# A change to a kernel

A Trainium2 kernel in Tile. Each change is traced through the code before it is run; then its result is given, and at the end why.

## The inputs

From the reference program:

~~~python
D_MODEL = 1024
BATCH = 1
SEQ = 512
DEPTH = 1
CHUNK = 64
SSD_EXPAND = 2
SSD_INNER = SSD_EXPAND * D_MODEL
SSD_HEADDIM = 64
SSD_HEADS = SSD_INNER // SSD_HEADDIM
SSD_GROUPS = 4
SSD_STATE = 128
SSD_CONV = 4
SSD_XBC = SSD_INNER + 2 * SSD_GROUPS * SSD_STATE
SSD_CHUNK = CHUNK
ATT_HEADS = 16
ATT_HEADDIM = 64
ATT_LATENT = 256
IDX_HEADS = 8
IDX_HEADDIM = 64
TOPK_MAX = 256
Q_BLOCK = 128
REL_BUCKETS = 32
REL_MAX_DIST = 128
D_FF = 2816
FFN_CONV = 3
DN_ALPHA = (2.0 * DEPTH) ** 0.25
DN_BETA = (8.0 * DEPTH) ** -0.25
LN_EPS = 1e-5
kernel_name = "hybrid_ssd_dsa_gated_deepnorm_block"
~~~

The reference program's inputs, by name, type and shape:

~~~text
x: float32 [1, 512, 1024]
ln_in_g: float32 [1024]
ln_in_b: float32 [1024]
w_in: float32 [1, 1024, 9064]
ssd_conv_w: float32 [1, 4, 3072]
ssd_conv_b: float32 [1, 3072]
ssd_dt_bias: float32 [1, 32]
ssd_A_log: float32 [1, 32]
ssd_D: float32 [1, 32]
ssd_norm_g: float32 [1, 2048]
att_kv_norm_g: float32 [1, 256]
att_w_uk: float32 [1, 16, 256, 64]
att_w_uv: float32 [1, 16, 256, 64]
idx_k_norm_g: float32 [1, 64]
idx_k_norm_b: float32 [1, 64]
rel_bias: float32 [32, 16]
w_br_ssd: float32 [1, 2048, 1024]
w_br_att: float32 [1, 1024, 1024]
w_out: float32 [1, 1024, 1024]
ln1_g: float32 [1, 1024]
ln1_b: float32 [1, 1024]
ffn_w_up: float32 [1, 1024, 5632]
ffn_conv_w: float32 [1, 3, 5632]
ffn_conv_b: float32 [1, 5632]
ffn_w_down: float32 [1, 2816, 1024]
ln2_g: float32 [1, 1024]
ln2_b: float32 [1, 1024]
~~~

## The kernel

This version passes the check below.

~~~python
import math
from contextlib import contextmanager
import numpy as np
import concourse.bass as bass
from concourse import mybir
from concourse._compat import with_exitstack
F32 = mybir.dt.float32
F32R = mybir.dt.float32r
AF = mybir.ActivationFunctionType
OP = mybir.AluOpType
PSUM = bass.MemoryType.PSUM
DRAM = bass.MemoryType.DRAM
P = 128
T = 512
NT = T // P
D = 1024
KD = D // P
NG = 4
NH = 32
FF = 2816
KF = FF // P
AH = 16
NP = AH // 2
EPS = 1e-5
ALPHA = 2.0 ** 0.25
BIG = 1e30
TOPK = 128
UW = 384
ATT_GATES = 2
VECS = [("ln_in_g", KD), ("ln_in_b", KD), ("kv_g", 2), ("conv_w", 96), ("conv_b", 24), ("norm_g", 16),
        ("ln1_g", KD), ("ln1_b", KD), ("ffn_w", 132), ("ffn_b", 44)]
ROWS = [("dt_bias", NH), ("A_log", NH), ("idx_g", 64), ("idx_b", 64)]
def _offsets(parts):
    o, out = 0, {}
    for name, n in parts:
        out[name] = slice(o, o + n)
        o += n
    return out, o
def bcast(ap, n, parts=P):
    return bass.AP(tensor=ap.tensor, offset=ap.offset, ap=[[0, parts], [1, n]])
def tok(i):
    return slice(i * P, (i + 1) * P)
def half_of(h):
    return slice(h * T, (h + 1) * T)
@with_exitstack
def block_kernel(ctx, tc, A, out):
    nc = tc.nc
    E = ctx.enter_context
    cst = E(tc.tile_pool(name="cst", bufs=1))
    sml = E(tc.tile_pool(name="sml", bufs=2))
    wrw = E(tc.tile_pool(name="wrw", bufs=2))
    whl = E(tc.tile_pool(name="whl", bufs=3))
    dram = E(tc.tile_pool(name="dram", bufs=1, space=DRAM))
    ps_ = E(tc.tile_pool(name="ps", bufs=1, space=PSUM))
    wk = E(tc.tile_pool(name="wk", bufs=1, side="right"))
    BUFS = {"k4": 2, "g4": 2, "xs": 8, "v": 6, "y8": 2, "m2": 11, "xd": 4, "cv": 3, "e2": 2, "tn": 4, "to": 2}
    def wt(tag, shape, name, dtype=F32):
        return wk.tile(shape, dtype, name=name, tag=tag, bufs=BUFS[tag])
    spread = ["m2", "m2", "xd", "m2", "cv", "m2", "m2", "xd", "m2", "cv", "m2", "xd", "m2", "cv", "m2", "xd"]
    spr = [0]
    def w16(name):
        spr[0] += 1
        return wt(spread[spr[0] % 16], [P, T], name, F32R)
    def ct(shape, name, dtype=F32):
        return cst.tile(shape, dtype, name=name, tag=name)
    def st(shape, name):
        return sml.tile(shape, F32, name=name, tag=name)
    def ps(tag, bufs=1):
        return ps_.tile([P, T], F32, name="p" + tag, tag=tag, bufs=bufs)
    def acc_tile():
        return ps("acc", 3)
    def tr_tile():
        return ps("tr", 2)
    rot = [0]
    def any_tile(tags):
        rot[0] += 1
        return ps(tags[rot[0] % len(tags)])
    def v3(t, n=NT, m=P):
        return t[:, :n * m].rearrange("p (a b) -> p a b", a=n)
    def flat(t):
        return t.rearrange("p a b -> p (a b)")
    xt = []
    for i in range(NT):
        t = wt("k4" if i < 2 else "g4", [P, D], "x")
        nc.sync.dma_start(t, A["x"][tok(i)])
        xt.append(t)
    voff, vn = _offsets(VECS)
    pvec = ct([P, vn], "pvec")
    nc.sync.dma_start(pvec, A["pvec"])
    vec = {n: pvec[:, s] for n, s in voff.items()}
    ones = ct([P, P], "ones")
    nc.gpsimd.memset(ones, 1.0)
    ident = ct([P, P], "ident")
    nc.gpsimd.affine_select(ident, ones, pattern=[[1, P]], base=0, channel_multiplier=-1,
                            compare_op=OP.is_equal, fill=0.0)
    mhalf = ct([P, NT], "mhalf")
    nc.gpsimd.memset(mhalf, -0.5)
    upper = ct([P, P], "upper")
    nc.gpsimd.affine_select(upper, ones, pattern=[[1, P]], base=0, channel_multiplier=-1,
                            compare_op=OP.is_ge, fill=0.0)
    lastrow = ct([P, P], "lastrow")
    nc.gpsimd.affine_select(lastrow, ones, pattern=[[0, P]], base=-(P - 1), channel_multiplier=1,
                            compare_op=OP.is_equal, fill=0.0)
    e_t = ct([P, NH], "e_t")
    nc.gpsimd.memset(e_t, math.e)
    last_pow, last_w = [None], [None]
    def rsqrt_small(src, scale, eps, n):
        v = st([P, n], f"rs_v{n}")
        nc.vector.tensor_scalar(v, src, scale, eps, OP.mult, OP.add)
        y = st([P, n], f"rs_y{n}")
        last_pow[0] = nc.gpsimd.tensor_tensor(y, v, mhalf[:, :n], OP.pow)
        return y
    def split(hi, lo, src):
        nc.scalar.activation(hi, src, AF.Copy)
        nc.vector.tensor_tensor(lo, src, hi.bitcast(F32), OP.subtract)
    def wload(src, ahead=400, lo_eng=None, dst=None):
        cols = src.shape[1]
        with tc.high_priority(offset=ahead):
            raw = wrw.tile([P, D], F32, name="wraw", tag="wraw")
            last_w[0] = nc.sync.dma_start(raw[:, :cols], src)
            if dst is None:
                hi = whl.tile([P, D], F32R, name="whi", tag="whi")
                lo = whl.tile([P, D], F32R, name="wlo", tag="wlo")
            else:
                hi, lo = dst
            nc.scalar.activation(hi[:, :cols], raw[:, :cols], AF.Copy)
            (lo_eng or nc.vector).tensor_tensor(lo[:, :cols], raw[:, :cols], hi[:, :cols].bitcast(F32),
                                                OP.subtract)
        return hi, lo
    def w_(name, s, **kw):
        return wload(A[name][s], **kw)
    last_pe = [None]
    def mm(p, a, b, start, stop):
        last_pe[0] = nc.tensor.matmul(p, a, b, start=start, stop=stop).ins
    def mm_t(p, a, b):
        last_pe[0] = nc.tensor.transpose(p, a, b).ins
    def mm3(p, w, ws, r, first, last):
        mm(p, w[0][:, ws], r[0], start=first, stop=False)
        mm(p, w[1][:, ws], r[0], start=False, stop=False)
        mm(p, w[0][:, ws], r[1], start=False, stop=last)
    def proj(p, w, rhs, off=0, m=P, part=None):
        n = len(rhs)
        for k in range(*(part or (0, n))):
            mm3(p, w, slice(off + k * m, off + (k + 1) * m), rhs[k], k == 0, k == n - 1)
    def proj_h(w, p=None):
        p = p or acc_tile()
        proj(p, w, hT)
        return p
    def tok_mm(p, x, w, i, h, first, last):
        for j, (a, b) in enumerate(((0, 0), (1, 0), (0, 1))):
            nc.tensor.matmul(p, x[a][:, tok(i)], w[b][h], start=first and j == 0, stop=last and j == 2)
    def halves(w):
        return [[t[:, half_of(h)] for h in range(2)] for t in w]
    def ln_stats(src):
        s = st([P, 2, 6], "ln_st")
        for j in range(2):
            nc.vector.bn_stats(s[:, j], src[:, half_of(j)])
        mv = st([P, 2], "ln_mv")
        nc.vector.bn_aggr(mv, s)
        return mv, rsqrt_small(mv[:, 1:2], 1.0, EPS, 1)
    def rms_bcast(sqs, n):
        s4 = tr_tile()
        for i in range(NT):
            for j, sq in enumerate(sqs):
                nc.tensor.matmul(s4[:, i:i + 1], sq[:, tok(i)], ones[:, 0:1],
                                 start=j == 0, stop=j == len(sqs) - 1)
        r = rsqrt_small(s4[:, :NT], 1.0 / n, EPS, NT)
        dg = wt("m2", [P, NT, P], "dg")
        nc.vector.tensor_tensor(dg, ident[:, None, :].to_broadcast([P, NT, P]),
                                r[:, :, None].to_broadcast([P, NT, P]), OP.mult)
        rb = tr_tile()
        nc.tensor.matmul(rb, ones, flat(dg), start=True, stop=True)
        return rb
    def stack_parts(even, odd, p, scale, cols):
        for dst, b in ((even, 0), (odd, 64)):
            src = p[b:b + 64, cols]
            nc.scalar.activation(dst[b:b + 64], src, AF.Copy, scale=scale)
            nc.vector.scalar_tensor_tensor(dst[64 - b:P - b], src, scale, dst[b:b + 64].bitcast(F32),
                                           OP.mult, OP.subtract)
    htok_d = dram.tile([P, NT, D], F32, name="htok_d")
    ac_d = dram.tile([NH, T], F32, name="ac_d")
    ea_d = dram.tile([NH, T], F32, name="ea_d")
    rb_d = dram.tile([AH, UW], F32, name="rb_d")
    rs_d = dram.tile([AH, P, UW], F32, name="rs_d")
    ga_d = dram.tile([KD, P, T], F32, name="ga_d")
    ms_c = tc.tile_pool(name="mssd", bufs=1)
    mssd = ms_c.__enter__().tile([P, KD, T], F32, name="mssd")
    kp_c = tc.tile_pool(name="keep", bufs=1)
    kp = kp_c.__enter__()
    hhi = kp.tile([P, KD, T], F32R, name="hhi")
    hlo = kp.tile([P, KD, T], F32R, name="hlo")
    hT = [(hhi[:, k], hlo[:, k]) for k in range(KD)]
    maskt = [kp.tile([P, P * (i + 1)], F32, name=f"mask{i}", tag=f"mask{i}") for i in range(NT)]
    m8 = kp.tile([P, 8], F32, name="m8")
    ckhi = kp.tile([P, 2, T], F32R, name="ckhi")
    cklo = kp.tile([P, 2, T], F32R, name="cklo")
    ckn = [(ckhi[:, k], cklo[:, k]) for k in range(2)]
    SH = [P, NT, NH]
    dt, dts, acT, cd = [kp.tile(SH, F32, name=n, tag=n) for n in ("dt", "dts", "acT", "cd")]
    wq = [wload(A["w_small"], ahead=0, lo_eng=nc.gpsimd)]
    wq += [w_("w_qi", j, ahead=0) for j in range(2)]
    for i in range(NT):
        mv, rs = ln_stats(xt[i])
        nc.vector.tensor_scalar(xt[i], xt[i], mv[:, 0:1], rs, OP.subtract, OP.mult)
    accs = [acc_tile() for _ in range(3)]
    trs = ["tr", "tr", "a", "b", "c", "tr", "tr", "a"]
    for k in range(KD):
        tr = tr_tile() if trs[k] == "tr" else ps(trs[k])
        for i in range(NT):
            nc.tensor.transpose(tr[:, tok(i)], xt[i][:, tok(k)], ident)
        hf = wt("v", [P, T], "hf")
        nc.vector.tensor_scalar(hf, tr, vec["ln_in_g"][:, k:k + 1], vec["ln_in_b"][:, k:k + 1], OP.mult, OP.add)
        split(hhi[:, k], hlo[:, k], hf)
    for j in range(2):
        gB, bB = [wt("m2", [P, T], n) for n in ("gB", "bB")]
        nc.sync.dma_start(gB, bcast(A["ln_in_g"][half_of(j)], T))
        nc.sync.dma_start(bB, bcast(A["ln_in_b"][half_of(j)], T))
        for i in range(NT):
            xh = xt[i][:, half_of(j)]
            nc.gpsimd.tensor_tensor(xh, xh, gB, OP.mult)
            nc.gpsimd.tensor_tensor(xh, xh, bB, OP.add)
            if j == 1:
                nc.sync.dma_start(htok_d[:, i], xt[i])
    hTq = [(a[:, P:], b[:, P:]) for a, b in hT]
    TQ = T - P
    for k in range(KD):
        mm3(accs[0][:104], wq[0], slice(k * 104, (k + 1) * 104), hT[k], k == 0, k == KD - 1)
        for j in (1, 2):
            mm3(accs[j][:, :TQ], wq[j], tok(k), hTq[k], k == 0, k == KD - 1)
    roff, rn = _offsets(ROWS)
    prow = wt("m2", [P, rn], "prow")
    nc.sync.dma_start(prow, bcast(A["prow"], rn))
    row = {n: prow[:, s] for n, s in roff.items()}
    smallT = wt("m2", [104, T], "smallT")
    nc.scalar.activation(smallT, accs[0][:104], AF.Copy)
    qis = [wt("y8", [P, 4, T - P], "qi", F32R) for _ in range(2)]
    qi = [qis[h // 4][:, h % 4] for h in range(8)]
    for j in range(2):
        stack_parts(qi[2 * j], qi[2 * j + 1], accs[1 + j], 1.0, slice(0, TQ))
    for j in range(2, 4):
        p = acc_tile()
        proj(p[:, :TQ], w_("w_qi", j), hTq)
        stack_parts(qi[2 * j], qi[2 * j + 1], p, 1.0, slice(0, TQ))
    smt = wt("xs", [P, NT, 104], "smt")
    tr = v3(tr_tile(), NT, 104)
    for i in range(NT):
        nc.tensor.transpose(tr[:, i], smallT[:, tok(i)], ident[:104, :104])
    nc.vector.tensor_copy(smt, tr)
    sp1 = wt("m2", [P, T], "sp1")
    mv4 = sp1[:, 192:200].rearrange("p (a b) -> p a b", a=NT)
    for i in range(NT):
        s = st([P, 6], "kst")
        nc.vector.bn_stats(s, smt[:, i, :64])
        nc.vector.bn_aggr(mv4[:, i], s)
    rs4 = rsqrt_small(mv4[:, :, 1], 1.0, EPS, NT)
    kn = wt("xs", [P, NT, 2, 64], "kn")
    for i in range(NT):
        nc.vector.tensor_scalar(kn[:, i, 0], smt[:, i, :64], mv4[:, i, 0:1], rs4[:, i:i + 1],
                                OP.subtract, OP.mult)
    K4 = [P, NT, 64]
    nc.vector.tensor_tensor(kn[:, :, 0], kn[:, :, 0], row["idx_g"][:, None, :].to_broadcast(K4), OP.mult)
    nc.vector.tensor_tensor(kn[:, :, 1], kn[:, :, 0], row["idx_b"][:, None, :].to_broadcast(K4), OP.add)
    nc.vector.tensor_copy(kn[:, :, 0], kn[:, :, 1])
    khi = wt("xs", [P, T], "khi", F32R)
    klo = wt("xs", [P, T], "klo", F32R)
    tr = tr_tile()
    for i in range(NT):
        nc.tensor.transpose(tr[:, tok(i)], kn[:, i].rearrange("p a b -> p (a b)"), ident)
    split(khi, klo, tr)
    wi = sp1[:, 160:192].rearrange("p (a b) -> p a b", a=NT)
    nc.vector.tensor_scalar(wi, smt[:, :, 96:104], 8.0 ** -0.5 * 64.0 ** -0.5, None, OP.mult)
    nc.vector.memset(maskt[0], 0.0)
    nc.vector.memset(maskt[0][:64, 64:], BIG)
    for i in range(1, NT):
        K = P * (i + 1)
        S = maskt[i]
        for h in range(8):
            p = any_tile("abc")
            b = 64 * (h % 2)
            nc.tensor.matmul(p[:, :K], qi[h][:, tok(i - 1)], khi[:, :K], start=True, stop=False)
            nc.tensor.matmul(p[:, :K], qi[h][b:b + 64, tok(i - 1)], klo[b:b + 64, :K], start=False, stop=True)
            r = wt("v", [P, T], "rel")
            nc.scalar.activation(r[:, :K], p[:, :K], AF.Relu)
            if h == 0:
                nc.vector.tensor_scalar(S, r[:, :K], wi[:, i, 0:1], None, OP.mult)
            else:
                nc.vector.scalar_tensor_tensor(S, r[:, :K], wi[:, i, h:h + 1], S, OP.mult, OP.add)
        nc.vector.memset(S[:64, K - 64:], -3.0e38)
    def select(i, after):
        S = maskt[i]
        for r in range(TOPK // 8):
            if r == 0:
                with tc.issue_after(after.ins):
                    nc.vector.max(out=m8, in_=S)
            else:
                nc.vector.max(out=m8, in_=S)
            nc.vector.match_replace(out=S, in_to_replace=m8, in_values=S, imm_value=-3.4e38)
        nc.vector.tensor_scalar(S, S, -3.2e38, BIG, OP.is_ge, OP.mult)
    dt4 = wt("m2", [P, 4, NT, NH], "dt4")
    u, e, s, s2 = [dt4[:, c] for c in range(4)]
    a = sp1[:, :NT * NH].rearrange("p (a b) -> p a b", a=NT)
    nc.vector.tensor_tensor(u, smt[:, :, 64:96], row["dt_bias"][:, None, :].to_broadcast(SH), OP.add)
    nc.vector.scalar_tensor_tensor(e, u, -1.0, u, OP.mult, OP.max)
    nc.scalar.activation(e, e, AF.Exp, scale=-1.0)
    nc.vector.tensor_scalar(s, e, 2.0, None, OP.add)
    nc.vector.reciprocal(s, s)
    nc.vector.tensor_tensor(s, s, e, OP.mult)
    nc.vector.tensor_tensor(s2, s, s, OP.mult)
    nc.vector.tensor_scalar(e, s2, 1.0 / 15.0, None, OP.mult)
    for c in (13, 11, 9, 7, 5, 3):
        nc.vector.scalar_tensor_tensor(e, e, 1.0 / c, s2, OP.add, OP.mult)
    nc.vector.scalar_tensor_tensor(e, e, 1.0, s, OP.add, OP.mult)
    nc.vector.tensor_scalar(u, u, 0.0, None, OP.max)
    nc.vector.scalar_tensor_tensor(dt, e, 2.0, u, OP.mult, OP.add)
    eA = sp1[:, 128:160]
    with tc.issue_after(last_pow[0].ins):
        nc.gpsimd.tensor_tensor(eA, e_t, row["A_log"], OP.pow)
    nc.vector.scalar_tensor_tensor(a, dt, -1.0, eA[:, None, :].to_broadcast(SH), OP.mult, OP.mult)
    ar = wt("m2", [NH, T], "ar")
    p = any_tile("abc")
    for c in range(NT):
        nc.tensor.matmul(p[:NH, tok(c)], a[:, c], upper, start=True, stop=True)
    nc.scalar.activation(ar, p[:NH], AF.Copy)
    nc.sync.dma_start(ac_d, ar)
    ear = wt("m2", [NH, T], "ear")
    nc.scalar.activation(ear, ar, AF.Exp)
    nc.sync.dma_start(ea_d, ear)
    p = any_tile("abc")
    for c in range(NT):
        nc.tensor.transpose(p[:, c * NH:(c + 1) * NH], ar[:, tok(c)], ident[:NH, :NH])
    nc.vector.tensor_copy(flat(acT), p[:, :NT * NH])
    p = any_tile("abc")
    nc.tensor.matmul(p[:, :NT * NH], lastrow, flat(acT), start=True, stop=True)
    nc.scalar.activation(flat(cd), p[:, :NT * NH], AF.Exp)
    nc.vector.tensor_tensor(flat(u), p[:, :NT * NH], flat(acT), OP.subtract)
    nc.scalar.activation(u, u, AF.Exp)
    nc.vector.tensor_tensor(dts, dt, u, OP.mult)
    ck = [wt("xs", [P, T], "ck") for _ in range(2)]
    cks = [wt("m2", [P, T], "cks") for _ in range(2)]
    for j in range(2):
        p = proj_h(w_("w_ckv", j))
        nc.scalar.activation(ck[j], p, AF.Copy)
        nc.scalar.activation(cks[j], p, AF.Square)
    rb = rms_bcast(cks, 256)
    for j in range(2):
        nc.vector.scalar_tensor_tensor(ck[j], ck[j], vec["kv_g"][:, j:j + 1], rb, OP.mult, OP.mult)
        split(ckhi[:, j], cklo[:, j], ck[j])
    Dv = ct([P, NH // 2], "Dv")
    Da = A["ssd_D"]
    for b in range(2):
        nc.sync.dma_start(Dv[b * 64:(b + 1) * 64],
                          bass.AP(tensor=Da.tensor, offset=Da.offset + b, ap=[[0, 64], [2, NH // 2]]))
    cwb = ct([P, 120], "cwb")
    nc.vector.tensor_scalar(cwb, pvec[:, voff["conv_w"].start:voff["conv_b"].stop], 0.5, None, OP.mult)
    ngh = ct([P, 16], "ngh")
    nc.vector.tensor_scalar(ngh, vec["norm_g"], 0.5, None, OP.mult)
    def conv_silu(dst, p, c):
        y = wt("cv", [P, T], "cv")
        nc.scalar.activation(y, p, AF.Identity, bias=cwb[:, 96 + c:97 + c], scale=cwb[:, 72 + c:73 + c])
        for k in (2, 1, 0):
            d = 3 - k
            nc.vector.scalar_tensor_tensor(y[:, d:], p[:, :T - d], cwb[:, 24 * k + c:24 * k + c + 1],
                                           y[:, d:], OP.mult, OP.add)
        nc.scalar.activation(dst, y, AF.Tanh)
        nc.vector.scalar_tensor_tensor(dst, dst, 1.0, y, OP.add, OP.mult)
    def ssd_in(g):
        bc = wt("k4", [P, 2, T], "bc")
        BT, CT = bc[:, 0], bc[:, 1]
        st_ = {"CT": CT, "xs": []}
        sins[g] = st_
        conv_silu(BT, proj_h(w_("w_xbc", 16 + g)), 16 + g)
        yield
        conv_silu(CT, proj_h(w_("w_xbc", 20 + g)), 20 + g)
        tr = v3(tr_tile())
        for c in range(NT):
            nc.tensor.transpose(tr[:, c], BT[:, tok(c)], ident)
        bt = wt("m2", [P, NT, P], "bt")
        nc.scalar.activation(bt, tr, AF.Copy)
        tr = v3(tr_tile())
        for c in range(NT):
            nc.tensor.matmul(tr[:, c], BT[:, tok(c)], CT[:, tok(c)], start=True, stop=True)
        cbm = wt("m2", [P, NT, P], "cbm")
        nc.vector.tensor_tensor(cbm, tr, upper[:, None, :].to_broadcast([P, NT, P]), OP.mult)
        st_["bt"], st_["cbm"] = bt, cbm
        yield
        for j in range(4):
            p = proj_h(w_("w_xbc", 4 * g + j))
            xj = wt("xs", [P, T], "xs")
            conv_silu(xj, p, 4 * g + j)
            st_["xs"].append(xj)
            yield
    def ssd_core(g, j):
        s_ = sins[g]
        CT, bt, cbm, x_ = s_["CT"], s_["bt"], s_["cbm"], s_["xs"][j]
        q = 4 * g + j
        h0 = 2 * q
        G = wt("g4", [P, 2, NT, P], "G")
        nc.sync.dma_start(G.rearrange("p a c l -> p a (c l)"),
                          bass.AP(tensor=ac_d.tensor, offset=ac_d.offset + h0 * T,
                                  ap=[[0, P], [T, 2], [1, T]]))
        eaB = wt("e2", [P, T], "eaB")
        for b in range(2):
            nc.sync.dma_start(eaB[b * 64:(b + 1) * 64], bcast(ea_d[h0 + b:h0 + b + 1, :], T, 64))
        tr = v3(tr_tile())
        for c in range(NT):
            nc.tensor.transpose(tr[:, c], x_[:, tok(c)], ident)
        X4, X3 = [P, NT, 2, 64], [P, NT - 1, 2, 64]
        xd = wt("xd", X4, "xd")
        xdd = wt("xd", X3, "xdd")
        tr4 = tr.rearrange("p c (h d) -> p c h d", h=2)
        hs2 = slice(h0, h0 + 2)
        nc.vector.tensor_tensor(xdd, tr4[:, :NT - 1], dts[:, :NT - 1, hs2, None].to_broadcast(X3), OP.mult)
        nc.vector.tensor_tensor(xd, tr4, dt[:, :, hs2, None].to_broadcast(X4), OP.mult)
        sp = v3(ps("a"), NT - 1)
        for c in range(NT - 1):
            nc.tensor.matmul(sp[:, c], bt[:, c], xdd[:, c].rearrange("p h d -> p (h d)"),
                             start=True, stop=True)
        pv = wt("m2", [P, NT - 1, P], "pv")
        nc.scalar.activation(pv[:, 0], sp[:, 0], AF.Copy)
        for c in range(1, NT - 1):
            for h in range(2):
                hs = slice(h * 64, (h + 1) * 64)
                nc.vector.scalar_tensor_tensor(pv[:, c, hs], pv[:, c - 1, hs],
                                               cd[:, c, h0 + h:h0 + h + 1], sp[:, c, hs],
                                               OP.mult, OP.add)
        for h in range(2):
            for c in range(NT):
                nc.vector.tensor_scalar(G[:, h, c], G[:, h, c], acT[:, c, h0 + h:h0 + h + 1], 0.0,
                                        OP.subtract, OP.min)
        nc.scalar.activation(G, G, AF.Exp)
        nc.vector.tensor_tensor(G, G, cbm[:, None].to_broadcast([P, 2, NT, P]), OP.mult)
        yo = ps("b")
        for c in range(1, NT):
            nc.tensor.matmul(yo[:, tok(c)], pv[:, c - 1], CT[:, tok(c)], start=True, stop=True)
        yd = ps("c")
        for c in range(NT):
            for h in range(2):
                nc.tensor.matmul(yd[h * 64:(h + 1) * 64, tok(c)], xd[:, c, h], G[:, h, c],
                                 start=True, stop=True)
        v = wt("v", [P, T], "v")
        nc.vector.tensor_tensor(eaB[:, P:], yo[:, P:], eaB[:, P:], OP.mult)
        last_v[0] = nc.vector.scalar_tensor_tensor(v, x_, Dv[:, q:q + 1], yd, OP.mult, OP.add)
        nc.gpsimd.tensor_tensor(v[:, P:], v[:, P:], eaB[:, P:], OP.add)
        p = proj_h(w_("w_z", q))
        zs = wt("m2", [P, T], "zs")
        nc.scalar.activation(zs, p, AF.Tanh, scale=0.5)
        nc.vector.scalar_tensor_tensor(zs, zs, 1.0, p, OP.add, OP.mult)
        nc.gpsimd.tensor_tensor(v, v, zs, OP.mult)
        if j == 0:
            s_["ssum"] = wt("m2", [P, T], "ssum")
            s_["v"] = []
            nc.scalar.activation(s_["ssum"], v, AF.Square)
        else:
            sq = wt("m2", [P, T], "sq")
            nc.scalar.activation(sq, v, AF.Square)
            nc.gpsimd.tensor_tensor(s_["ssum"], s_["ssum"], sq, OP.add)
        s_["v"].append(v)
    def ssd_norm(g):
        vs = sins[g]["v"]
        rb = rms_bcast([sins[g]["ssum"]], 4 * T)
        yhi = wt("y8", [P, 4, T], "yhi", F32R)
        ylo = wt("y8", [P, 4, T], "ylo", F32R)
        for j in range(4):
            q = 4 * g + j
            nc.vector.scalar_tensor_tensor(vs[j], vs[j], ngh[:, q:q + 1], rb, OP.mult, OP.mult)
            split(yhi[:, j], ylo[:, j], vs[j])
        return [(yhi[:, j], ylo[:, j]) for j in range(4)]
    def ssd_out(g, yg, s):
        w = w_("w_br_ssd", 4 * g + s)
        for j in range(2):
            n = 2 * s + j
            p = acc_tile()
            proj(p, w, yg, off=T * j)
            if g == 0:
                nc.scalar.activation(mssd[:, n], p, AF.Copy)
            else:
                nc.vector.tensor_tensor(mssd[:, n], mssd[:, n], p, OP.add)
    def gate(sg, w):
        nc.scalar.activation(sg, proj_h(w), AF.Tanh, scale=0.5)
    def gate_att(n):
        sg = wt("m2", [P, T], "sga")
        gate(sg, w_("w_ga", n))
        nc.sync.dma_start(ga_d[n], sg)
    def t5_rows():
        ohb = wt("m2", [32, T], "ohb")
        oh, rbias = ohb[:, :UW], ohb[:, UW:UW + AH]
        nc.sync.dma_start(oh, A["t5_onehot"])
        nc.sync.dma_start(rbias, A["rel_bias"])
        rf = wt("m2", [AH, T], "rf")
        rrow, rfar = rf[:, :UW], rf[:, UW:UW + 1]
        p = any_tile("abc")
        nc.tensor.matmul(p[:AH, :UW], rbias, oh, start=True, stop=True)
        nc.vector.tensor_copy(rfar, p[:AH, 0:1])
        nc.vector.tensor_scalar(rrow, p[:AH, :UW], rfar, -1.0, OP.subtract, OP.mult)
        nc.sync.dma_start(rb_d, rrow)
        nc.sync.dma_start(rs_d, bass.AP(tensor=rb_d.tensor, offset=rb_d.offset, ap=[[UW, AH], [0, P], [1, UW]]))
    sins, last_v, pins, ga = {}, [None], [], 0
    for _ in ssd_in(0):
        pass
    for g in range(NG):
        nxt = ssd_in(g + 1) if g < NG - 1 else None
        for j in range(4):
            ssd_core(g, j)
            if (g, j) in ((2, 1), (3, 0), (3, 2)):
                pins.append(last_v[0])
            if g == 1 and j == 1:
                t5_rows()
            for _ in range((3, 1, 1, 1)[j]):
                if nxt:
                    next(nxt)
                elif j < 3:
                    gate_att(ga)
                    ga += 1
            if g:
                if j == 0:
                    yg = ssd_norm(g - 1)
                for s in range(*((0, 0), (0, 1), (1, 2), (2, 4))[j]):
                    ssd_out(g - 1, yg, s)
        if nxt:
            next(nxt, None)
    for i in range(1, NT):
        select(i, pins[i - 1])
    yg = ssd_norm(NG - 1)
    for n in range(ga, KD - ATT_GATES):
        gate_att(n)
    for s in range(4):
        ssd_out(NG - 1, yg, s)
    V = {}
    for n in range(2):
        w = w_("w_uv", n)
        for i in range(NT):
            p = acc_tile()
            for k in range(2):
                ws = half_of(k)
                for j, (x_, y_) in enumerate(((ckhi, 0), (cklo, 0), (ckhi, 1))):
                    nc.tensor.matmul(p, x_[:, k, tok(i)], w[y_][:, ws],
                                     start=k == 0 and j == 0, stop=k == 1 and j == 2)
            V[i, n] = wt("xs", [P, T], "V")
            nc.scalar.activation(V[i, n], p, AF.Copy)
    yT = [None] * KD
    wk_ = [None]
    seg_end = [None]
    @contextmanager
    def segment():
        if seg_end[0] is None:
            yield
        else:
            with tc.issue_after(seg_end[0]):
                yield
        seg_end[0] = last_pe[0]
    def pair_q(r):
        p = proj_h(w_("w_q", r))
        Q = wt("g4", [P, 2, T], "Q", F32R)
        stack_parts(Q[:, 0], Q[:, 1], p, -0.125, slice(0, T))
        return Q
    def pair_k(r):
        if r % 4 == 0:
            wk_[0] = w_("w_uk", r // 4)
        p = acc_tile()
        proj(p, wk_[0], ckn, off=256 * (r % 4))
        Kh = wt("k4", [P, 2, T], "Kh", F32R)
        Kl = wt("e2", [P, T], "Kl", F32R)
        for hh, b in ((0, 0), (1, 64)):
            hs, os_ = slice(b, b + 64), slice(64 - b, P - b)
            nc.scalar.activation(Kh[hs, hh], p[hs], AF.Copy)
            nc.vector.tensor_tensor(Kl[hs], p[hs], Kh[hs, hh].bitcast(F32), OP.subtract)
            nc.vector.tensor_copy(Kh[os_, hh], Kh[hs, hh].bitcast(F32))
        return Kh, Kl
    def head_exp(r, hh, Q, Kh, Kl):
        h = 2 * r + hh
        hs = slice(hh * 64, (hh + 1) * 64)
        toe = wt("to", [P, 2 * P], "toe")
        nc.sync.dma_start(toe, bass.AP(tensor=rs_d.tensor, offset=rs_d.offset + h * P * UW + P - 1,
                                       ap=[[UW - 1, P], [1, 2 * P]]))
        mn = st([P, NT], "mn")
        mf = st([P, NT], "mf")
        sm = st([P, NT], "sm")
        L = []
        for i in range(NT):
            K = P * (i + 1)
            f = max(K - 2 * P, 0)
            tm = wt("tn", [P, 2 * P], "tm")
            nc.gpsimd.tensor_tensor(tm[:, :K - f], maskt[i][:, f:], toe[:, 2 * P - K + f:], OP.add)
            p = tr_tile()
            mm(p[:, :K], Q[:, hh, tok(i)], Kh[:, hh, :K], start=True, stop=False)
            mm(p[:, :K], Q[hs, hh, tok(i)], Kl[hs, :K], start=False, stop=True)
            l = wt("v", [P, T], "l")
            ic = slice(i, i + 1)
            if f:
                nc.vector.tensor_tensor_reduce(l[:, :f], p[:, :f], maskt[i][:, :f], scale=1.0, scalar=3.0e38,
                                               op0=OP.add, op1=OP.min, accum_out=mf[:, ic])
            nc.vector.tensor_tensor_reduce(l[:, f:K], p[:, f:K], tm[:, :K - f], scale=1.0,
                                           scalar=mf[:, ic] if f else 3.0e38,
                                           op0=OP.add, op1=OP.min, accum_out=mn[:, ic])
            nc.scalar.activation(l[:, :K], l[:, :K], AF.Exp, bias=mn[:, ic], scale=-1.0,
                                 accum_out=sm[:, ic])
            L.append(l)
        return L, sm
    def head_transpose(L, sm):
        pt = wt("y8", [P, 3, T], "pt")
        rc = st([P, NT], "rc")
        nc.vector.reciprocal(rc, sm)
        for i in range(NT):
            K = P * (i + 1)
            nc.vector.tensor_scalar(L[i][:, :K], L[i][:, :K], rc[:, i:i + 1], None, OP.mult)
            tr = v3(any_tile("ab"))
            for j in range(i + 1):
                mm_t(tr[:, j], L[i][:, tok(j)], ident)
            m = min(i + 1, 3)
            nc.vector.tensor_copy(pt[:, :m, tok(i)], tr[:, :m])
            if i == 3:
                nc.scalar.activation(pt[:, 1, :P], tr[:, 3], AF.Copy)
        return pt
    def pair_out(r, PT):
        o = ps("c")
        n, hb = divmod(2 * r, 8)
        for j in range(NT):
            for hh in range(2):
                hs = slice(hh * 64, (hh + 1) * 64)
                rhs = PT[hh][:, j, j * P:] if j < 3 else PT[hh][:, 1, :P]
                mm(o[hs, j * P:], V[j, n][:, (hb + hh) * 64:(hb + hh + 1) * 64], rhs,
                   start=j == 0, stop=j == NT - 1)
        yT[r] = (w16("yahi"), w16("yalo"))
        split(*yT[r], o)
    def gate_ssd(n):
        w = w_("w_gs", n)
        p = acc_tile()
        proj(p, w, hT, part=(0, 4))
        yield
        proj(p, w, hT, part=(4, KD))
        sg = wt("m2", [P, T], "sgs")
        nc.scalar.activation(sg, p, AF.Tanh, scale=0.5)
        nc.vector.scalar_tensor_tensor(mssd[:, n], sg, 1.0, mssd[:, n], OP.add, OP.mult)
        yield
    qkv = (pair_q(0), *pair_k(0))
    PT = None
    for r in range(NP):
        gs = gate_ssd(r)
        with segment():
            E0 = head_exp(r, 0, *qkv)
        with segment():
            if PT:
                pair_out(r - 1, PT)
            if r < NP - 1:
                nk = pair_k(r + 1)
            next(gs)
        with segment():
            P0 = head_transpose(*E0)
        with segment():
            E1 = head_exp(r, 1, *qkv)
        with segment():
            if r < NP - 1:
                qkv = (pair_q(r + 1), *nk)
            next(gs)
            if r >= NP - ATT_GATES:
                gate_att(r)
        with segment():
            PT = (P0, head_transpose(*E1))
    with segment():
        pair_out(NP - 1, PT)
    mlos = [wt("y8", [P, 4, T], "mlo", F32R) for _ in range(2)]
    mT = []
    for n in range(KD):
        w = w_("w_br_att", n)
        sg = wt("v", [P, T], "sg")
        with tc.issue_after(last_w[0].ins):
            nc.sync.dma_start(sg, ga_d[n])
        p = acc_tile()
        proj(p, w, yT)
        nc.vector.scalar_tensor_tensor(sg, sg, 1.0, p, OP.add, OP.mult)
        nc.vector.tensor_tensor(sg, sg, mssd[:, n], OP.add)
        m = (wt("xs", [P, T], "mhi", F32R), mlos[n // 4][:, n % 4])
        nc.scalar.activation(m[0], sg, AF.Copy, scale=0.5)
        nc.vector.scalar_tensor_tensor(m[1], sg, 0.5, m[0].bitcast(F32), OP.mult, OP.subtract)
        mT.append(m)
    kp_c.__exit__(None, None, None)
    KR = 3
    wo_c = tc.tile_pool(name="wout", bufs=1, reuse_waits="tile")
    wop = wo_c.__enter__()
    accs = [tr_tile(), tr_tile()] + [ps(t) for t in "abc"] + [acc_tile() for _ in range(3)]
    for k in range(KR):
        w = halves(w_("w_out", k))
        for i in range(NT):
            for h in range(2):
                tok_mm(accs[2 * i + h], mT[k], w, i, h, k == 0, False)
    wo = {}
    for k in range(KR, KD):
        d = [wop.tile([P, D], F32R, name=f"wo{k}{j}", tag=f"wo{k}{j}") for j in range(2)]
        wo[k] = halves(w_("w_out", k, dst=d))
    h1 = [wt("k4" if i < 2 else "g4", [P, D], "h1") for i in range(NT)]
    l1r = {(n, j): wt("v", [P, T], "l1" + n) for j in range(2) for n in "gb"}
    with tc.issue_after(last_w[0].ins):
        for i in range(NT):
            nc.sync.dma_start(h1[i], htok_d[:, i])
        for (n, j), t in l1r.items():
            nc.sync.dma_start(t, bcast(A["ln1_" + n][half_of(j)], T))
    h1T = [(w16("h1hi"), w16("h1lo")) for _ in range(KD)]
    for i in range(NT):
        for h in range(2):
            for k in range(KR, KD):
                tok_mm(accs[2 * i + h], mT[k], wo[k], i, h, False, k == KD - 1)
            ws = half_of(h)
            nc.vector.scalar_tensor_tensor(h1[i][:, ws], h1[i][:, ws], ALPHA, accs[2 * i + h], OP.mult, OP.add)
        mv, rs = ln_stats(h1[i])
        nc.vector.tensor_scalar(h1[i], h1[i], mv[:, 0:1], rs, OP.subtract, OP.mult)
        for k4 in range(2):
            tr = v3(tr_tile())
            for k in range(4):
                nc.tensor.transpose(tr[:, k], h1[i][:, tok(4 * k4 + k)], ident)
            hf = wt("e2", [P, 4, P], "hf1")
            for k in range(4):
                kk = 4 * k4 + k
                hi, lo = h1T[kk]
                nc.scalar.activation(hf[:, k], tr[:, k], AF.Identity, bias=vec["ln1_b"][:, kk:kk + 1],
                                     scale=vec["ln1_g"][:, kk:kk + 1])
                split(hi[:, tok(i)], lo[:, tok(i)], hf[:, k])
        for j in range(2):
            hh_ = h1[i][:, half_of(j)]
            nc.gpsimd.tensor_tensor(hh_, hh_, l1r["g", j], OP.mult)
            nc.gpsimd.tensor_tensor(hh_, hh_, l1r["b", j], OP.add)
    wo_c.__exit__(None, None, None)
    ms_c.__exit__(None, None, None)
    NL = 31
    fp = E(tc.tile_pool(name="f", bufs=1, reuse_waits="tile"))
    f8 = {}
    def f_tile(c):
        if c < NL:
            return fp.tile([P, T], F32R, name=f"f{c}", tag=f"f{c}")
        c -= NL
        if c < 8:
            return wt("xs", [P, T], "fx", F32R)
        c -= 8
        if c % 4 == 0:
            f8[c // 4] = wt("y8", [P, 4, T], "fy", F32R)
        return f8[c // 4][:, c % 4]
    fw, fb = vec["ffn_w"], vec["ffn_b"]
    fT = []
    def up_out(n, pa, pb):
        uv = []
        for j, p in enumerate((pa, pb)):
            c = n + j * KF
            y = wt("v", [P, T], "u")
            nc.scalar.activation(y, p, AF.Identity, bias=fb[:, c:c + 1], scale=fw[:, 88 + c:89 + c])
            for k in (1, 0):
                d = 2 - k
                nc.vector.scalar_tensor_tensor(y[:, d:], p[:, :T - d], fw[:, 44 * k + c:44 * k + c + 1],
                                               y[:, d:], OP.mult, OP.add)
            uv.append(y)
        nc.scalar.activation(uv[0], uv[0], AF.Silu)
        nc.vector.tensor_tensor(uv[0], uv[0], uv[1], OP.mult)
        f = (f_tile(2 * n), f_tile(2 * n + 1))
        split(*f, uv[0])
        fT.append(f)
    w = [w_("w_up", s) for s in range(3)]
    accs = [acc_tile() for _ in range(3)]
    for k in range(KD):
        for j in range(3):
            mm3(accs[j], w[j], tok(k), h1T[k], k == 0, k == KD - 1)
    pend = accs
    for s in range(3, 2 * KF + 1):
        if len(pend) >= 2:
            up_out(len(fT), pend[0], pend[1])
            pend = pend[2:]
        if s < 2 * KF:
            p = acc_tile() if s % 2 else any_tile("abc")
            proj(p, w_("w_up", s), h1T)
            pend.append(p)
    KL = 4
    accs = [tr_tile(), tr_tile()] + [ps(t) for t in "abc"] + [acc_tile() for _ in range(3)]
    for k in range(KF - KL):
        w = halves(w_("w_down", k))
        for i in range(NT):
            for h in range(2):
                tok_mm(accs[2 * i + h], fT[k], w, i, h, k == 0, False)
    wl = {}
    for k in range(KF - KL, KF):
        with tc.high_priority(offset=400):
            raw = wrw.tile([P, D], F32, name="wraw", tag="wraw")
            last_w[0] = nc.sync.dma_start(raw, A["w_down"][k])
            wl[k] = [[w16("wd") for _ in range(2)] for _ in range(2)]
            for h in range(2):
                split(wl[k][0][h], wl[k][1][h], raw[:, half_of(h)])
    l2r = {(n, j): wt("v", [P, T], "l2" + n) for j in range(2) for n in "gb"}
    with tc.issue_after(last_w[0].ins):
        for (n, j), t in l2r.items():
            nc.sync.dma_start(t, bcast(A["ln2_" + n][half_of(j)], T))
    for i in range(NT):
        for h in range(2):
            for k in range(KF - KL, KF):
                tok_mm(accs[2 * i + h], fT[k], wl[k], i, h, False, k == KF - 1)
            ws = half_of(h)
            nc.vector.scalar_tensor_tensor(h1[i][:, ws], h1[i][:, ws], ALPHA, accs[2 * i + h], OP.mult, OP.add)
        mv, rs = ln_stats(h1[i])
        for h in range(2):
            t = h1[i][:, half_of(h)]
            nc.vector.scalar_tensor_tensor(t, t, mv[:, 0:1], l2r["g", h], OP.subtract, OP.mult)
            nc.vector.scalar_tensor_tensor(t, t, rs, l2r["b", h], OP.mult, OP.add)
            nc.sync.dma_start(out[tok(i), half_of(h)], t)
def _tiles(w):
    K, N = w.shape
    return np.ascontiguousarray(w.reshape(K // P, P, N // P, P).transpose(2, 1, 0, 3)).reshape(N // P, P, K)
def _chan(v):
    n = v.shape[-1]
    return np.ascontiguousarray(np.moveaxis(v.reshape(-1, n // P, P), 2, 0)).reshape(P, -1)
_THR = [1, 2, 3, 4, 5, 6, 7, 8, 12, 16, 23, 32, 46, 64, 91]
def _layout(inp):
    i = {k: np.asarray(v) for k, v in inp.items()}
    w = i["w_in"][0]
    o = np.cumsum([0, 2048, 3072, 32, 1024, 256, 512, 64, 8, 1024, 1024])
    z, xbc, dt, q, ckv, qi, ki, wi, gs, ga = [w[:, a:b] for a, b in zip(o[:-1], o[1:])]
    A = {"x": i["x"][0], "w_qi": _tiles(qi), "w_ckv": _tiles(ckv), "w_xbc": _tiles(xbc), "w_z": _tiles(z),
         "w_q": _tiles(q), "w_gs": _tiles(gs), "w_ga": _tiles(ga)}
    sm = np.concatenate([ki, dt, wi], 1).reshape(KD, P, 104)
    A["w_small"] = np.ascontiguousarray(sm.transpose(1, 0, 2)).reshape(P, KD * 104)
    br = i["w_br_ssd"][0].reshape(NG, 4, P, KD, P).transpose(0, 3, 2, 1, 4)
    A["w_br_ssd"] = np.ascontiguousarray(br.reshape(NG, 4, 2, P, T).transpose(0, 1, 3, 2, 4)).reshape(16, P, D)
    uk = i["att_w_uk"][0].reshape(2, 4, 2, 2, P, 64)
    A["w_uk"] = np.ascontiguousarray(uk.transpose(0, 4, 1, 3, 2, 5)).reshape(2, P, D)
    uv = i["att_w_uv"][0].reshape(2, 8, 2, P, 64)
    A["w_uv"] = np.ascontiguousarray(uv.transpose(0, 3, 2, 1, 4)).reshape(2, P, D)
    A["w_br_att"] = _tiles(i["w_br_att"][0])
    A["w_out"] = i["w_out"][0].reshape(KD, P, D)
    up = _tiles(i["ffn_w_up"][0]).reshape(2, KF, P, D)
    A["w_up"] = np.ascontiguousarray(up.transpose(1, 0, 2, 3)).reshape(2 * KF, P, D)
    A["w_down"] = i["ffn_w_down"][0].reshape(KF, P, D)
    vecs = {"ln_in_g": i["ln_in_g"], "ln_in_b": i["ln_in_b"], "kv_g": i["att_kv_norm_g"][0],
            "conv_w": i["ssd_conv_w"][0], "conv_b": i["ssd_conv_b"][0], "norm_g": i["ssd_norm_g"][0],
            "ln1_g": i["ln1_g"][0], "ln1_b": i["ln1_b"][0], "ffn_w": i["ffn_conv_w"][0],
            "ffn_b": i["ffn_conv_b"][0]}
    A["pvec"] = np.concatenate([_chan(vecs[n]) for n, _ in VECS], 1)
    rows = {"dt_bias": i["ssd_dt_bias"], "A_log": i["ssd_A_log"], "idx_g": i["idx_k_norm_g"],
            "idx_b": i["idx_k_norm_b"]}
    A["prow"] = np.concatenate([rows[n][0] for n, _ in ROWS])
    A["ssd_D"] = i["ssd_D"][0]
    A["ln_in_g"], A["ln_in_b"] = i["ln_in_g"], i["ln_in_b"]
    for n in ("ln1", "ln2"):
        A[n + "_g"], A[n + "_b"] = i[n + "_g"][0], i[n + "_b"][0]
    A["rel_bias"] = i["rel_bias"]
    rel = np.arange(UW) - 255
    n = np.abs(rel)
    b = (n[:, None] >= np.array(_THR)[None]).sum(1) + np.where(rel > 0, 16, 0)
    A["t5_onehot"] = (np.arange(32)[:, None] == b[None]).astype(np.float32)
    return A
def kernel(**inputs):
    import concourse.bacc as _bacc
    import concourse.tile as _tile
    from concourse.bass_utils import run_bass_kernel_spmd as _run
    nc = _bacc.Bacc("TRN2", target_bir_lowering=False, num_devices=1)
    arrays, args = {}, {}
    for name, a in _layout(inputs).items():
        a = np.ascontiguousarray(a)
        arrays[f"in_{name}_dram"] = a
        args[name] = nc.dram_tensor(f"in_{name}_dram", a.shape, mybir.dt.from_np(a.dtype),
                                    kind="ExternalInput").ap()
    out = nc.dram_tensor("out_0_dram", (T, D), F32, kind="ExternalOutput").ap()
    with _tile.TileContext(nc, schedule_with_timeline_sim=True) as tc:
        block_kernel(tc, args, out)
    r = _run(nc, [arrays], core_ids=[0])
    return r.results[0]["out_0_dram"].reshape(1, T, D)
~~~

## The check

Each version is built for the chip and then run in the instruction-level simulator with its race detector on. The run must end, and the outputs must be finite and agree with the reference within bounds. A version can fail by a data race, a semaphore race, a deadlock, NaN or inf, wrong values, a read of memory that it has not written, or a refusal by the build. The simulator fills memory that was never written with NaN and refuses most reads of bytes that still belong to an earlier tile. Tile gives a tile its slot at its first write; tiles of one tag take their slots in the order in which the code first writes them, while other ready work may be reordered; a deadlock over slots is found when the kernel is built. The race detector takes semaphore waits and drains, with what follows from them, as order. Queue order serves between TensorE's matmuls and transposes, except in the row-tile case below; on another engine it does not order a compute instruction's write after an earlier compute instruction's read, whatever the distance. It also counts as data races, when nothing orders them, two engines on one PSUM bank and 32-partition quadrant, reads included; two matmuls from different row tiles of one tiling mode into one bank and quadrant; and two Pool instructions in which different Q7 cores both read or both write the same 16 partitions, the cores being counted from each operand's start partition. A wait on an engine's compute instruction covers its earlier compute instructions. Most reads of SBUF or PSUM bytes last written under another tensor's name are refused, padding included.

## Change 1, to the kernel above

~~~diff
--- before.py
+++ after.py
@@ -1,5 +1,5 @@
+import itertools
 import math
-from contextlib import contextmanager
 import numpy as np
 import concourse.bass as bass
 from concourse import mybir
@@ -27,6 +27,7 @@
 TOPK = 128
 UW = 384
 ATT_GATES = 2
+NOSYNC = mybir.DependencyInfo(mybir.DependencyClass.NoSync, mybir.DependencyReason.DATA)
 VECS = [("ln_in_g", KD), ("ln_in_b", KD), ("kv_g", 2), ("conv_w", 96), ("conv_b", 24), ("norm_g", 16),
         ("ln1_g", KD), ("ln1_b", KD), ("ffn_w", 132), ("ffn_b", 44)]
 ROWS = [("dt_bias", NH), ("A_log", NH), ("idx_g", 64), ("idx_b", 64)]
@@ -129,11 +130,15 @@
         return hi, lo
     def w_(name, s, **kw):
         return wload(A[name][s], **kw)
-    last_pe = [None]
+    last_pe, chain = [None], [False]
+    def pe(ins):
+        if chain[0] and last_pe[0] is not None:
+            tc.add_manual_dep(ins, last_pe[0].name, NOSYNC, reason="order")
+        last_pe[0] = ins
     def mm(p, a, b, start, stop):
-        last_pe[0] = nc.tensor.matmul(p, a, b, start=start, stop=stop).ins
+        pe(nc.tensor.matmul(p, a, b, start=start, stop=stop).ins)
     def mm_t(p, a, b):
-        last_pe[0] = nc.tensor.transpose(p, a, b).ins
+        pe(nc.tensor.transpose(p, a, b).ins)
     def mm3(p, w, ws, r, first, last):
         mm(p, w[0][:, ws], r[0], start=first, stop=False)
         mm(p, w[1][:, ws], r[0], start=False, stop=False)
@@ -539,25 +544,16 @@
             nc.scalar.activation(V[i, n], p, AF.Copy)
     yT = [None] * KD
     wk_ = [None]
-    seg_end = [None]
-    @contextmanager
-    def segment():
-        if seg_end[0] is None:
+    def steps(p, w, rhs, off=0):
+        for k in range(len(rhs)):
+            proj(p, w, rhs, off=off, part=(k, k + 1))
             yield
-        else:
-            with tc.issue_after(seg_end[0]):
-                yield
-        seg_end[0] = last_pe[0]
-    def pair_q(r):
-        p = proj_h(w_("w_q", r))
-        Q = wt("g4", [P, 2, T], "Q", F32R)
-        stack_parts(Q[:, 0], Q[:, 1], p, -0.125, slice(0, T))
-        return Q
-    def pair_k(r):
+    def pair_in(r, res):
         if r % 4 == 0:
             wk_[0] = w_("w_uk", r // 4)
+        w = w_("w_q", r)
         p = acc_tile()
-        proj(p, wk_[0], ckn, off=256 * (r % 4))
+        yield from steps(p, wk_[0], ckn, off=256 * (r % 4))
         Kh = wt("k4", [P, 2, T], "Kh", F32R)
         Kl = wt("e2", [P, T], "Kl", F32R)
         for hh, b in ((0, 0), (1, 64)):
@@ -565,8 +561,22 @@
             nc.scalar.activation(Kh[hs, hh], p[hs], AF.Copy)
             nc.vector.tensor_tensor(Kl[hs], p[hs], Kh[hs, hh].bitcast(F32), OP.subtract)
             nc.vector.tensor_copy(Kh[os_, hh], Kh[hs, hh].bitcast(F32))
-        return Kh, Kl
-    def head_exp(r, hh, Q, Kh, Kl):
+        p = acc_tile()
+        yield from steps(p, w, hT)
+        Q = wt("g4", [P, 2, T], "Q", F32R)
+        stack_parts(Q[:, 0], Q[:, 1], p, -0.125, slice(0, T))
+        res[:] = Q, Kh, Kl
+    def gate_steps(n, att):
+        w = w_("w_ga" if att else "w_gs", n)
+        p = acc_tile()
+        yield from steps(p, w, hT)
+        sg = wt("m2", [P, T], "sgs")
+        nc.scalar.activation(sg, p, AF.Tanh, scale=0.5)
+        if att:
+            nc.sync.dma_start(ga_d[n], sg)
+        else:
+            nc.vector.scalar_tensor_tensor(mssd[:, n], sg, 1.0, mssd[:, n], OP.add, OP.mult)
+    def head_exp(r, hh, Q, Kh, Kl, fill):
         h = 2 * r + hh
         hs = slice(hh * 64, (hh + 1) * 64)
         toe = wt("to", [P, 2 * P], "toe")
@@ -595,8 +605,9 @@
             nc.scalar.activation(l[:, :K], l[:, :K], AF.Exp, bias=mn[:, ic], scale=-1.0,
                                  accum_out=sm[:, ic])
             L.append(l)
+            fill()
         return L, sm
-    def head_transpose(L, sm):
+    def head_transpose(L, sm, fill):
         pt = wt("y8", [P, 3, T], "pt")
         rc = st([P, NT], "rc")
         nc.vector.reciprocal(rc, sm)
@@ -610,6 +621,7 @@
             nc.vector.tensor_copy(pt[:, :m, tok(i)], tr[:, :m])
             if i == 3:
                 nc.scalar.activation(pt[:, 1, :P], tr[:, 3], AF.Copy)
+            fill()
         return pt
     def pair_out(r, PT):
         o = ps("c")
@@ -620,44 +632,43 @@
                 rhs = PT[hh][:, j, j * P:] if j < 3 else PT[hh][:, 1, :P]
                 mm(o[hs, j * P:], V[j, n][:, (hb + hh) * 64:(hb + hh + 1) * 64], rhs,
                    start=j == 0, stop=j == NT - 1)
+            yield
         yT[r] = (w16("yahi"), w16("yalo"))
         split(*yT[r], o)
-    def gate_ssd(n):
-        w = w_("w_gs", n)
-        p = acc_tile()
-        proj(p, w, hT, part=(0, 4))
-        yield
-        proj(p, w, hT, part=(4, KD))
-        sg = wt("m2", [P, T], "sgs")
-        nc.scalar.activation(sg, p, AF.Tanh, scale=0.5)
-        nc.vector.scalar_tensor_tensor(mssd[:, n], sg, 1.0, mssd[:, n], OP.add, OP.mult)
-        yield
-    qkv = (pair_q(0), *pair_k(0))
-    PT = None
+    def drain(it):
+        for _ in it:
+            pass
+    qkv = []
+    drain(pair_in(0, qkv))
+    out_prev = iter(())
+    chain[0] = True
     for r in range(NP):
-        gs = gate_ssd(r)
-        with segment():
-            E0 = head_exp(r, 0, *qkv)
-        with segment():
-            if PT:
-                pair_out(r - 1, PT)
-            if r < NP - 1:
-                nk = pair_k(r + 1)
-            next(gs)
-        with segment():
-            P0 = head_transpose(*E0)
-        with segment():
-            E1 = head_exp(r, 1, *qkv)
-        with segment():
-            if r < NP - 1:
-                qkv = (pair_q(r + 1), *nk)
-            next(gs)
-            if r >= NP - ATT_GATES:
-                gate_att(r)
-        with segment():
-            PT = (P0, head_transpose(*E1))
-    with segment():
-        pair_out(NP - 1, PT)
+        nxt = []
+        parts = [pair_in(r + 1, nxt)] if r < NP - 1 else []
+        parts += [gate_steps(r, False)] + ([gate_steps(r, True)] if r >= NP - ATT_GATES else [])
+        units = sum((10, 8, 8)[:len(parts)]) if r < NP - 1 else 8 * len(parts)
+        work = itertools.chain(*parts)
+        plan, done = [0.0], [0]
+        def filler(*ws):
+            ws = list(ws)
+            def fill():
+                w, o = ws.pop(0)
+                for _ in range(o):
+                    next(out_prev, None)
+                plan[0] += w * units / 18
+                while done[0] < round(plan[0]):
+                    next(work, None)
+                    done[0] += 1
+            return fill
+        E0 = head_exp(r, 0, *qkv, filler((0, 0), (1, 0), (1, 0), (2, 1)))
+        P0 = head_transpose(*E0, filler((0, 1), (0, 1), (0.5, 1), (0.5, 1)))
+        E1 = head_exp(r, 1, *qkv, filler((0, 0), (2, 0), (2, 0), (4, 0)))
+        PT = (P0, head_transpose(*E1, filler((0, 0), (1, 0), (2, 0), (2, 0))))
+        drain(work)
+        out_prev = pair_out(r, PT)
+        qkv = nxt
+    drain(out_prev)
+    chain[0] = False
     mlos = [wt("y8", [P, 4, T], "mlo", F32R) for _ in range(2)]
     mT = []
     for n in range(KD):
~~~

### Trace

1. The diff, in order.
- Imports: `itertools` in, `contextmanager` out.
- `NOSYNC` is added, a NoSync dependency record.
- `pe(ins)`: with `chain[0]` set, `tc.add_manual_dep(ins, last_pe[0].name, NOSYNC)` links each matmul or transpose issued through `mm`/`mm_t` to the one before.
- `segment`, `pair_q` and `pair_k` go. `steps` and `pair_in` come in (tags acc, k4, e2, g4, weights whi/wlo).
- `gate_steps` (acc, m2, `ga_d`, `mssd`) replaces `gate_ssd` and the attention-time use of `gate_att`.
- `head_exp` and `head_transpose` call `fill()` after each of four row blocks.
- `pair_out` becomes a generator with a yield per j (bank c, reads of the two `pt` tiles, V).
- The main loop uses `filler`, `work`, `out_prev`, and sets the chain on around it.

2. `pair_in` and `filler` arithmetic. `steps(p, wk_[0], ckn, ...)` yields 2 times and `steps(p, w, hT)` 8 times, so 10; a gate yields 8. For r=0..5 `units` = 18, for r=6 it is 26, for r=7 it is 16. The weights are 4 + 1 + 8 + 5 = 18, so `plan` ends at `units`. `drain(work)` then runs the last gate's tail; `res[:] = Q, Kh, Kl` is set earlier, when `work` passes from `pair_in` to the gate, so before `qkv = nxt`. The closures read `out_prev`, `work` and `units` only within their own trip. Closed.

3. Start and stop flags of split projections. `proj(..., part=(k, k+1))` uses `n = len(rhs)`, so start comes only at k=0 and stop only at k = n-1. `off + k*m` gives 256*(r%4) + 0 and + 128 for `ckn`. Banks stay per tile, one group each. Closed.

4. Weight slots. `whi` has 3 buffers. In trip r=3, `pair_in(4)` loads w_uk and w_q, later w_gs: at most three in use, `wk_` being the long-lived one. At r=6 `w_ga` is loaded when `pair_in` and w_gs have finished their reads. Each new load waits on readers already written earlier in the code. Closed.

5. K, Q and gate buffers. Kh (k4, 2), Kl (e2, 2) and Q (g4, 2): pair r+1 is written while r is live, and the r-1 readers precede it in code. The tag "m2" tile `sgs` has 11 slots. Rows 6 and 7 of `ga_d` are written through `gate_steps(r, True)` for r=6,7; rows 0 to 5 earlier. No row is left unwritten.

6. How does `pair_out(r-1)` fall against the fills in trip r=1? Fills call `next(out_prev, None)` `o` times.
- E0: (0,0),(1,0),(1,0),(2,1): the only call comes after block i=3, and runs `ps("c")` and the j=0 matmuls.
- P0: (0,1),(0,1),(0.5,1),(0.5,1): after i=0, j=1; after i=1, j=2; after i=2, j=3; after i=3, the `split`.
Five calls complete the generator, so the counts agree and `yT[0]` is set.

7. Which `pt` slots are held then? `"y8": 2`, and BUFS is untouched. Trip 0 wrote P0(0) and P1(0) with `pt = wt("y8", [P, 3, T], "pt")`, filling both slots. P0(1) is first written in trip 1 by `nc.vector.tensor_copy(pt[:, :m, tok(i)], tr[:, :m])` at i=0. It needs P0(0) released, and a release depends on all accessors of P0(0). `pair_out(0)` reads `PT[hh][:, j, j * P:]` for j<3 and `PT[hh][:, 1, :P]` for j=3, so hh=0 at j=3 is the last read of P0(0).

8. Can the j=3 matmuls run ahead of that copy, although written later? They need V, P0(0), P1(0) and bank c, none of which depends on P0(1). Without further edges the scheduler could issue them first. The chain adds an edge: `mm` passes through `pe`, so each j=3 matmul follows the PE instruction before it. By step 6 that line runs back through any filler projection to the transposes `mm_t(tr[:, j], L[i][:, tok(j)], ident)` of block i=2.

9. What do the i=2 transposes need? `tr = v3(any_tile("ab"))` alternates tags a and b, each `bufs=1`. Nothing between the blocks advances `rot`: `pair_out` calls `ps("c")`, the rest `acc_tile`. So i=0 takes one bank, i=1 the other, and i=2 the bank of i=0. Its first write waits for the release of the i=0 tile, whose reader is the `tensor_copy` into `pt` at i=0.

10. The ring for r=1:
- copy i=0 into P0(1) waits for P0(0) to be released;
- that waits for `pair_out(0)` j=3, hh=0;
- the chain puts it behind the i=2 transposes;
- these wait for the i=0 bank;
- that bank waits for copy i=0.
Does any spare slot open it? y8 has two slots, both live, since P1(0) is also read at j=3. Banks a and b have one each. `tr_tile` is a different tag. No priority choice removes an edge. The removed code ran the whole of `pair_out(r - 1, PT)` before `head_transpose(*E0)`, so P0(r-1) had its last reader ahead of the new `pt`.

11. Is the direction of the manual edge decisive? If `ins` depends on `last_pe`, the ring above stands. Read the other way, each earlier matmul would wait for its successor, against the accumulation dependencies of one group in `mm3`, which is also a cycle.

12. Remaining places: `head_exp` fills sit after the `Exp`, with its `tr` tiles in two buffers whose readers do not need later PE work. In `head_transpose(*E1)` no `out_prev` calls remain; P1(1) needs P1(0), whose reads are all written earlier. Bank c is written by PE over four fills and read only by `split`; the Trainium skill's PSUM page warns about open groups in one bank and quadrant, but each half `o[hs]` lies on its own quadrants. Within one half, j=0 starts over the full width and later j accumulate. No fault.

13. Weighing: the slot ring in trip 1 does not depend on timing and is found while Tile assigns slots, before any simulation. No data fault can be met earlier. The forecast is a deadlock at the build.

Verdict before the run: it deadlocks (chance of passing: 5 in 100).

### Result

The version deadlocked.

~~~text
DeadlockException: Deadlock detected!
Tile whi_4754 (needed by I-4756, InstActivation from kernel.py::127) is waiting for a slot of tag 'whi' (without tag= or offset=, a tile's tag is its name) of pool 'whl' (bufs=3); all of that tag's slots are held by whi_4233, whi_4526, whi_4673.
Tile wraw_4980 (needed by I-4981, InstDMACopy from kernel.py::121) is waiting for a slot of tag 'wraw' (without tag= or offset=, a tile's tag is its name) of pool 'wrw' (bufs=2); all of that tag's slots are held by wraw_4752, wraw_4899.
Tile tm_4736 (needed by I-4737, InstTensorTensor from kernel.py::593) is waiting for a slot of tag 'tn' of pool 'wk' (bufs=4); all of that tag's slots are held by tm_4617, tm_4625, tm_4639, tm_4654.
Tile toe_4959 (needed by I-4960, InstDMACopy from kernel.py::583) is waiting for a slot of tag 'to' of pool 'wk' (bufs=2); all of that tag's slots are held by toe_4731, toe_4840.
Tile pt_4573 (needed by I-4579, InstTensorCopy from kernel.py::621) is waiting for a slot of tag 'y8' of pool 'wk' (bufs=2); all of that tag's slots are held by pt_4355, pt_4459.
Tile pb_4590 (needed by I-4591, InstMatmult from kernel.py::141) is waiting for a slot of tag 'b' of pool 'ps' (bufs=1); all of that tag's slots are held by pb_4577.
If the tiles on a line above must be live at the same time, raise bufs= for their tag or give some of them another tag.
  line 867, in kernel: with _tile.TileContext(nc, schedule_with_timeline_sim=True) as tc:
~~~

## Trying a fix

Step 10 found it: pt_4573 is P0(1), waiting at I-4579 on y8 slots held by P0(0), pt_4355, and P1(0), pt_4459; pb_4590 is the i=2 transpose bank behind pb_4577. All `pair_out(r - 1)` reads must be emitted before `head_transpose(*E0)`, so the `o` counts move into E0.

~~~diff
--- before.py
+++ after.py
@@ -661,6 +661,6 @@
                     done[0] += 1
             return fill
-        E0 = head_exp(r, 0, *qkv, filler((0, 0), (1, 0), (1, 0), (2, 1)))
-        P0 = head_transpose(*E0, filler((0, 1), (0, 1), (0.5, 1), (0.5, 1)))
+        E0 = head_exp(r, 0, *qkv, filler((0, 1), (1, 1), (1, 1), (2, 2)))
+        P0 = head_transpose(*E0, filler((0, 0), (0, 0), (0.5, 0), (0.5, 0)))
         E1 = head_exp(r, 1, *qkv, filler((0, 0), (2, 0), (2, 0), (4, 0)))
         PT = (P0, head_transpose(*E1, filler((0, 0), (1, 0), (2, 0), (2, 0))))
~~~

E0 now makes five calls: j=0 to j=3 and the split. Every reader of both old `pt` tiles, and every matmul the chain puts before it, then precedes the first write of the new `pt`, so the ring is open. The weights still sum to 18, and slot counts and space are unchanged. Bank c and the acc, v, k4, g4 and whi slots wait only on earlier code. A fault hidden in later trips or at the tail is the remaining risk, a small one. Chance of passing: 90 in 100.

The patched version passed the check.

The run confirms that the build completes and the outputs pass; the patched version was not run on a chip. It cures the ring and keeps the chain, giving up the interleaving of `pair_out` with P0's transposes. "must be emitted before `head_transpose(*E0)`" is too strong: by the code, the j=3 matmuls only have to stand in the chain ahead of the i=2 transposes, a placement that no run tested. No other place needs mending.

## Why change 1 failed

The rule comes from the check: a tile takes its slot at its first write, so a tag whose slots are all held blocks that write until an old tile's last reader has run. The NoSync edges come from `pe`. Before the change, the whole of `pair_out(r - 1, PT)` stood ahead of `head_transpose(*E0)`, so no last read waited behind the new transposes.

On a chip. The build stops while the instructions are being ordered, so no program exists and nothing reaches a chip.

The trace in hindsight. Steps 7 to 10 decided it and hold. Recounting gives weights 4 + 1 + 8 + 5 = 18, units of 18, 26 and 16, and five `next` calls, as stated. The doubt in step 11 about the edge's direction is settled in practice: the patched version keeps the chain and builds. The `whi`, `wraw`, `tn` and `toe` lines of the message are likely work stalled behind the ring, and the passing run showed no second fault.

To carry over. When an explicit chain fixes the order of TensorE instructions and another stage's work is interleaved into it, check that the last reads of an old tile stand in the chain before any TensorE instruction that waits, directly or through another tag whose slots are all held (here a one-buffer PSUM bank), on the write needing that tile's slot.
